# Hymba block: windowed attention beside gated delta rule, then squared-ReLU FFN

A Trainium2 kernel in Tile, and a series of changes to it. Each change is traced through the code, then its result is given.

The kernel projects the normalised input into attention and delta-rule operands with three-term float32r matmuls and spills queries, keys, values and gates to DRAM tiles. Python generators emit the work, and `interleave` always resumes the one with the smallest accumulated cost over weight. The first `interleave` runs most of the projections beside the delta recurrence; the second runs `attention()`, the rest of `delta` and the remaining value-projection steps. SBUF pages come from tagged pools with fixed slot counts, and dependence tracking in program order makes each load from a DRAM tile wait for the stores written ahead of it. TensorE multiplies into PSUM banks, ScalarE and VectorE evacuate them, GpSimd helps with SBUF work, and `out_proj` and `ffn` follow.

## The inputs

The reference program's inputs, by name, type and shape:

~~~text
x: float32 [1, 1024, 1024]
mix_norm_gain: float32 [1, 1024]
w_in: float32 [1, 1024, 3592]
att_q_gain: float32 [1, 64]
att_k_gain: float32 [1, 64]
rel_bias: float32 [1, 8, 513]
att_out_gain: float32 [1, 512]
dn_conv_w: float32 [1, 4, 1536]
dn_a_log: float32 [1, 4]
dn_dt_bias: float32 [1, 4]
dn_out_gain: float32 [1, 128]
w_out: float32 [1, 1024, 1024]
ffn_norm_gain: float32 [1, 1024]
w_ff1: float32 [1, 1024, 4096]
w_ff2: float32 [1, 4096, 1024]
~~~

## The kernel

This version passes the check below. Parts that the changes do not touch are left out, as marked.

~~~python
from contextlib import ExitStack
import concourse.bass as bass
import concourse.tile as tile
from concourse import bass_utils, mybir
from concourse.masks import make_identity
from concourse._compat import with_exitstack
F32 = mybir.dt.float32
F32R = mybir.dt.float32r
AF = mybir.ActivationFunctionType
ALU = mybir.AluOpType
AX = mybir.AxisListType
P = 128
SEQ = 1024
DM = 1024
NKT = DM // P
NT = SEQ // P
TH = 512
TPH = TH // P
ATT_H = 8
ATT_D = 64
MAX_REL = 256
DN_H = 4
CONV_K = 4
DFF = 4 * DM
FB = 512
EPS = 1e-6
NEG = -1.0e30
AQ, AK, AV = 0, 512, 1024
DQ, DK, DV = 1536, 2048, 2560
DG, DAB = 3072, 3584
WIN = 640
N_W = 10
ORDER = "OSMOSMFSOMOSMSL"
LATE = 2
EARLY = 5
RS = "a"
NV = 4
WV = 6
@with_exitstack
def hymba_kernel(
    ctx: ExitStack,
    tc: tile.TileContext,
    x: bass.AP,
    x_t: bass.AP,
    mix_gain: bass.AP,
    w_in: bass.AP,
    q_gain: bass.AP,
    k_gain: bass.AP,
    bias_win: bass.AP,
    att_gain: bass.AP,
    conv_w: bass.AP,
    a_log: bass.AP,
    dt_bias: bass.AP,
    dn_gain: bass.AP,
    w_out: bass.AP,
    ffn_gain: bass.AP,
    w_ff1: bass.AP,
    w_ff2: bass.AP,
    out: bass.AP,
):
    nc = tc.nc
    PS = bass.MemoryType.PSUM
    cpool = ctx.enter_context(tc.tile_pool(name="cpool", bufs=1))
    spool = ctx.enter_context(tc.tile_pool(name="spool", bufs=12))
    dram = ctx.enter_context(tc.tile_pool(name="dram", bufs=1, space=bass.MemoryType.DRAM))
    quarters = ctx.enter_context(tc.tile_pool(name="quarters", bufs=6))
    mixer = ctx.enter_context(ExitStack())
    slots = {"x": 2, "jq": 2, "jv": 2, "jg": 2, "raw": 2, "cv": 5, "pp": 7, "dk": 8, "wr": 3, "on": 2, "wh": N_W,
             "u": 24, "wl": N_W}
    pools = {tag: mixer.enter_context(tc.tile_pool(name="pool_" + tag, bufs=n)) for tag, n in slots.items()}
    mpool = mixer.enter_context(tc.tile_pool(name="mpool", bufs=1))
    ps_a = mixer.enter_context(tc.tile_pool(name="ps_a", bufs=3, space=PS))
    ps_t = mixer.enter_context(tc.tile_pool(name="ps_t", bufs=2, space=PS))
    ps_o = mixer.enter_context(tc.tile_pool(name="ps_o", bufs=1, space=PS))
    ps_d = mixer.enter_context(tc.tile_pool(name="ps_d", bufs=2, space=PS))
    def page(tag, name, dt=F32, w=512):
        return pools[tag].tile([P, w], dt, tag=tag, name=name, bufs=slots[tag])
    def quarter(name, dt=F32):
        return quarters.tile([P, 4 * 512], dt, tag="m", name=name, bufs=6)
    def q4(t):
        return t.rearrange("p (k c) -> p k c", k=4)
    def part(t, i):
        return t[:, i * 512:(i + 1) * 512]
    def small(st, name, n):
        return spool.tile([P, 16 if st == "t" else 8], F32, tag="sm" + st, name=name)[:, 0:n]
    def bank(pool, name):
        return pool.tile([P, 512], F32, tag="bk", name=name)
    def b4(ap):
        return ap.rearrange("p (a b) -> p a b", a=4)
    ident = cpool.tile([P, P], F32, name="ident")
    make_identity(nc, ident)
    tri_u = mpool.tile([P, P], F32, name="tri_u")
    tri_s = mpool.tile([P, P], F32, name="tri_s")
    ones = cpool.tile([P, P], F32, name="ones")
    nc.gpsimd.memset(ones, 1.0)
    for t, pat, cm, base in ((tri_u, 1, -1, 0), (tri_s, -1, 1, -1)):
        nc.gpsimd.affine_select(
            out=t, in_=ones, pattern=[[pat, P]], compare_op=ALU.is_ge,
            fill=0.0, base=base, channel_multiplier=cm,
        )
    tri_ur = mpool.tile([P, P], F32R, name="tri_ur")
    tri_sr = mpool.tile([P, P], F32R, name="tri_sr")
    nc.vector.tensor_copy(tri_ur, tri_u)
    nc.vector.tensor_copy(tri_sr, tri_s)
    mhalf = cpool.tile([P, 16], F32, name="mhalf")
    nc.gpsimd.memset(mhalf, -0.5)
    def rsqrt(st, ss, n, scale, eps, name, out=None):
        eng = nc.vector if st in RS else nc.gpsimd
        v = small(st, name + "_v", n)
        eng.tensor_scalar(v, ss, scale, eps, ALU.mult, ALU.add)
        y = small(st, name + "_y", n)
        nc.gpsimd.tensor_tensor(y, v, mhalf[:, 0:n], ALU.pow)
        t = small(st, name + "_t", n)
        r = small(st, name + "_r", n) if out is None else out
        eng.tensor_tensor(t, y, y, ALU.mult)
        if st in RS:
            nc.vector.scalar_tensor_tensor(t, t, -0.5, v, ALU.mult, ALU.mult)
            nc.vector.scalar_tensor_tensor(r, t, 1.5, y, ALU.add, ALU.mult)
            return r
        nc.gpsimd.tensor_tensor(t, t, v, ALU.mult)
        nc.gpsimd.tensor_scalar(t, t, -0.5, 1.5, ALU.mult, ALU.add)
        nc.gpsimd.tensor_tensor(r, y, t, ALU.mult)
        return r
    def split(src, hi, lo, hi_eng, lo_eng):
        if hi_eng is nc.scalar:
            nc.scalar.copy(hi, src)
        else:
            hi_eng.tensor_copy(hi, src)
        lo_eng.tensor_tensor(lo, src, hi.bitcast(F32), ALU.subtract)
    lo_turn = [0]
    def load_w(src, name, tags=("wh", "wl")):
        raw = page("wr", name + "_r")
        nc.sync.dma_start(out=raw, in_=src)
        hi = page(tags[0], name + "_h", F32R)
        lo = page(tags[1], name + "_l", F32R)
        lo_turn[0] += 1
        split(raw, hi, lo, nc.scalar, nc.gpsimd if lo_turn[0] % 2 else nc.vector)
        return hi, lo
    def mm3(ps, terms):
        n = 3 * len(terms)
        i = 0
        for (ah, al), (bh, bl) in terms:
            for a, b in ((ah, bh), (ah, bl), (al, bh)):
                nc.tensor.matmul(ps, a, b, start=(i == 0), stop=(i == n - 1))
                i += 1
    mgain = cpool.tile([P, NKT], F32, name="mgain")
    r_col = cpool.tile([P, NT], F32, name="r_col")
# ... lines 148 to 151 left out
    def load_xt(hf, k):
        raw = page("dk", f"xt{hf}{k}")
        nc.sync.dma_start(out=raw, in_=x_t[k, :, hf * TH:(hf + 1) * TH])
        if not hf and not k:
            nc.sync.dma_start(out=mgain, in_=mix_gain)
        hi, lo = u[hf][k]
# ... lines 158 to 169 left out
    def row_load(src, w, name):
        t = mpool.tile([P, w], F32, name=name)
        nc.sync.dma_start(out=t, in_=src.partition_broadcast(P))
        return t
    fgain = cpool.tile([P, NKT], F32, name="fgain")
    nc.sync.dma_start(out=fgain, in_=ffn_gain)
    gqk = mpool.tile([P, 3], F32, name="gqk")
# ... lines 177 to 180 left out
    again = mpool.tile([P, 4], F32, name="again")
# ... lines 182 to 186 left out
    cw = mpool.tile([P, 12, CONV_K], F32, name="cw")
    nc.sync.dma_start(out=cw, in_=conv_w)
    nc.vector.tensor_scalar(cw, cw, 0.5, None, ALU.mult)
    dng = mpool.tile([P, 1], F32, name="dng")
    nc.sync.dma_start(out=dng, in_=dn_gain)
    wab = mpool.tile([P, NKT, 8], F32, name="wab")
    nc.sync.dma_start(out=wab, in_=w_in[:, DAB:DAB + 8].rearrange("(k p) c -> p k c", p=P))
    wab2 = mpool.tile([P, NKT, 16], F32R, name="wab2")
    split(wab, wab2[:, :, 0:8], wab2[:, :, 8:16], nc.scalar, nc.vector)
    state = [mpool.tile([P, 4, P], F32, name=f"state{i}") for i in range(2)]
    nc.gpsimd.memset(state[0], 0.0)
    q_dr = dram.tile([NT, 64, 2, 2, 512], F32, name="q_dr")
    k_dr = dram.tile([4, 2, P, SEQ], F32, name="k_dr")
    v_dr = dram.tile([NT, P, 512], F32, name="v_dr")
    dq_dr = dram.tile([NT, P, 4, P], F32, name="dq_dr")
    dv_dr = dram.tile([NT, P, 4, P], F32, name="dv_dr")
    dg_dr = dram.tile([NT, P, 4, P], F32, name="dg_dr")
    a_dr = dram.tile([NT, P, 512], F32, name="a_dr")
    x_dr = dram.tile([NT * 4, 32, 4, 32], F32, name="x_dr")
    y_dr = dram.tile([NT * 4, 32, 4, 32], F32, name="y_dr")
    kt_dr = dram.tile([NT, P, 512], F32, name="kt_dr")
    h_dr = dram.tile([2, 2, P, 4, TH], F32, name="h_dr")
    f_dr = dram.tile([DFF // P, P, SEQ], F32, name="f_dr")
    mix = [[None, None], [None, None]]
    def row_scales(squares, hf, name, col, row):
        ps = bank(ps_t, f"{name}col{hf}")
        for q in range(TPH):
            for i, acc in enumerate(squares):
                nc.tensor.matmul(ps[:, q:q + 1], acc[:, q * P:(q + 1) * P], ones[:, 0:1], start=(i == 0),
                                 stop=(i == len(squares) - 1))
        rsqrt("a", ps[:, 0:TPH], TPH, 1.0 / DM, EPS, f"{name}{hf}", col)
        ps = bank(ps_t, f"{name}row{hf}")
        for q in range(TPH):
            nc.tensor.matmul(ps[:, q * P:(q + 1) * P], col[:, q:q + 1].broadcast_to([P, P]), ident,
                             start=True, stop=True)
        nc.scalar.copy(row, ps)
    def interleave(*gens, until=None):
        done = [0.0] * len(gens)
        live = set(range(len(gens)))
        while live:
            i = min(live, key=lambda k: done[k])
            g, w = gens[i]
            try:
                done[i] += next(g) / w
            except StopIteration:
                live.discard(i)
                if i == until:
                    return
    def load_block(col, name):
        return [load_w(w_in[k * P:(k + 1) * P, col:col + 512], f"{name}_{k}") for k in range(NKT)]
    def proj_T(u, w, ct, name):
        ps = bank(ps_a, name)
        s = slice(ct * P, (ct + 1) * P)
        mm3(ps, [((w[k][0][:, s], w[k][1][:, s]), u[k]) for k in range(NKT)])
        return ps
    def proj_N(u, w, t, name):
        ps = bank(ps_a, name)
        s = slice(t * P, (t + 1) * P)
        mm3(ps, [((u[k][0][:, s], u[k][1][:, s]), w[k]) for k in range(NKT)])
        return ps
    def silu2(y, dst, name):
        th = page("cv", name + "_th")
        nc.scalar.activation(th, y, AF.Tanh)
        nc.vector.scalar_tensor_tensor(dst, th, 1.0, y, ALU.add, ALU.mult)
    def spill(dst, hf, ct, src):
        nc.sync.dma_start(out=dst[4 * hf:4 * hf + 4, :, ct, :].rearrange("c p t -> p c t"), in_=b4(src))
    def first_proj(hf, pools):
        ps = [bank(p, f"dk{hf}{ct}_ps") for ct, p in enumerate(pools)]
        for k in range(NKT):
            (ah, al), (bh, bl) = w_dk[k], u[hf][k]
            for ct in range(len(ps)):
                s = slice(ct * P, (ct + 1) * P)
                for m, (a, b) in enumerate(((ah, bh), (ah, bl), (al, bh))):
                    nc.tensor.matmul(ps[ct], a[:, s], b, start=(k + m == 0), stop=(k == NKT - 1 and m == 2))
        return ps
    def delta_proj(u, col, base, name, dst, res=None, w=None, first=None):
        w = w or load_block(col, f"w{name}")
        tl = mpool.tile([P, 4, 3], F32, name=f"tl{name}")
# ... lines 265 to 296 left out
    def gate_proj(u):
        w = load_block(DG, "wg")
        for hf in range(2):
            for ct in range(4):
                n = f"g{hf}{ct}"
                ps = proj_T(u[hf], w, ct, n + "_ps")
                y = page("cv", n + "_y")
                nc.vector.scalar_tensor_tensor(y, ps, 0.5, r_row[hf], ALU.mult, ALU.mult)
                silu2(y, y, n)
                spill(dg_dr, hf, ct, y)
                yield 5200
    def ab_proj(u):
# ... lines 309 to 320 left out
        def s3(ap):
            return ap.rearrange("p (t c) -> p t c", c=4)
        lo, hi, a, b, m, g, e = (mpool.tile([P, 32], F32, name=f"ab_{k}") for k in ("lo", "hi", "a", "b", "m", "g", "e"))
# ... lines 324 to 335 left out
        beta = mpool.tile([P, 32], F32, name="beta")
# ... lines 337 to 342 left out
        edec = mpool.tile([P, 3, 32], F32, name="edec")
        nc.scalar.activation(edec.rearrange("p a b -> p (a b)"), dps[:, 0:96], AF.Exp)
        br, br2, nbr, ned = (mpool.tile([P, 32], F32, name=k) for k in ("br", "br2", "nbr", "ned"))
        nc.vector.tensor_scalar(ned, edec[:, 0, :], -1.0, None, ALU.mult)
        gh = mpool.tile([P, 32], F32R, name="gh")
        gl = mpool.tile([P, 32], F32, name="gl")
# ... lines 349 to 351 left out
    mark = mpool.tile([P, 1], F32, name="mark")
    def att_proj(u, col, kind):
        w = load_block(col, f"wa{kind}")
        for t in range(NT):
            n = f"a{kind}{t}"
            ps = proj_N(u[t // TPH], w, t % TPH, n + "_ps")
            if kind == "v":
                vs = page("raw", n + "_s", w=516)[:, 0:512]
                nc.scalar.mul(vs, ps, r_col[:, t:t + 1])
                nc.sync.dma_start(out=v_dr[t], in_=vs)
                if t == NV - 1:
                    nc.gpsimd.tensor_copy(mark, vs[:, 0:1])
                yield 5200
# ... lines 365 to 379 left out
            hi = page("on", n + "_h", F32R)
            lo = page("dk", n + "_l", F32R)
            if kind == "q":
                nc.scalar.mul(hi, tp, gqk[:, 2:3])
# ... lines 384 to 399 left out
    def bc_mask(m):
        return m.unsqueeze(1).broadcast_to([P, 4, P])
    def bc_row(s):
        return s.unsqueeze(2).broadcast_to([P, 4, P])
    def four(ps, lhs, rhs):
        for h in range(4):
            hs = slice(h * P, (h + 1) * P)
            nc.tensor.matmul(ps[:, hs], lhs(h, hs), rhs(h, hs), start=True, stop=True)
    def four_t(ps, src):
        for h in range(4):
            nc.tensor.transpose(ps[:, h * P:(h + 1) * P], src(h), ident)
    def head(t):
        return lambda h: t[:, h * P:(h + 1) * P]
    def decay(tag, n, ab, h4, msk, lhs, eng):
        g1 = page(tag, n + "g1", F32R)
        g2 = page(tag, n + "g2", F32R)
        eng.tensor_tensor(b4(g1), bc_mask(msk), bc_row(ab["gh"][:, h4]), ALU.mult)
        nc.gpsimd.tensor_tensor(b4(g2), bc_mask(msk), bc_row(ab["gl"][:, h4]), ALU.mult)
        dp = bank(ps_d, n + "d")
        nc.tensor.matmul(dp, lhs, g1, start=True, stop=False)
        nc.tensor.matmul(dp, lhs, g2, start=False, stop=True)
        L = page(tag, n)
        nc.scalar.activation(L, dp, AF.Exp)
        return L
    last_delta = [None]
    def sumsq(sq, st, tp, n):
        last_delta[0] = nc.scalar.activation(sq, tp, AF.Square).ins
        ss = small(st, n + "_ss", 4)
        nc.vector.tensor_reduce(ss, b4(sq), AX.X, ALU.add)
        return ss
    def delta_prep(kT, ab):
        for c in range(NT):
# ... lines 432 to 440 left out
            L = decay("pp", n + "_L", ab, h4, tri_s, tri_ur, nc.vector)
# ... lines 442 to 449 left out
            A = page("pp", n + "_A")
# ... lines 451 to 483 left out
    def delta_merge(c, res):
        n = f"m{c}"
        Ap, Yp, s1 = (page("pp", n + k) for k in ("_ab", "_yb", "_s1"))
        A, Y = b4(Ap), b4(Yp)
        X = s1[:, 384:512].rearrange("p (h e) -> p h e", h=4)
# ... lines 489 to 529 left out
    def delta_state(c, ab, kTs, Ys, D):
        n = f"c{c}"
        T = "dk" if c < EARLY else "wh" if c + 1 < NT else "jv"
# ... lines 533 to 554 left out
        Y = Ys.pop(c)
        four(pvn, lambda h, hs: Y[:, hs], lambda h, hs: rr[:, hs])
        vn = page(T, n + "_vn")
        nc.scalar.copy(vn, pvn)
        yield 900
        pq = bank(ps_d, n + "_pq")
        four(pq, lambda h, hs: dq[:, hs], lambda h, hs: S[:, h, :])
        o = page("cv", n + "_o")
        nc.vector.tensor_tensor(b4(o), b4(pq), bc_row(ab["edec"][:, 0, h4]), ALU.mult)
        yield 900
        pS = bank(ps_d, n + "_pS")
        four(pS, lambda h, hs: ktail[:, hs], lambda h, hs: vn[:, hs])
        for h in range(4):
            nc.vector.scalar_tensor_tensor(
                S2[:, h, :], S[:, h, :], ab["edec"][:, 2, 4 * c + h:4 * c + h + 1],
                pS[:, h * P:(h + 1) * P], ALU.mult, ALU.add)
        D[c] = dq, dg, vn, o
        yield 900
    def delta_out(c, ab, kTs, D):
        n = f"c{c}"
        T = "dk" if c < EARLY else "wh" if c + 1 < NT else "cv"
        h4 = slice(4 * c, 4 * c + 4)
        kT = kTs[c]
        dq, dg, vn, o = D.pop(c)
        Lt = decay(T, n + "_Lt", ab, h4, tri_u, tri_sr, nc.gpsimd)
        yield 450
        tp = bank(ps_d, n + "_tpq")
        four_t(tp, head(dq))
        nq = rsqrt("c", sumsq(tp, "c", tp, n + "q"), 4, 1.0, EPS, n + "q")
        qs = small("c", n + "_qs", 4)
        nc.gpsimd.tensor_scalar(qs, nq, P ** -0.5, None, ALU.mult)
        q2 = small("c", n + "_q2", 4)
        nc.gpsimd.tensor_tensor(q2, qs, qs, ALU.mult)
        yield 500
        mp = bank(ps_d, n + "_mt")
        four(mp, lambda h, hs: kT[:, hs], lambda h, hs: dq[:, hs])
        att = page(T, n + "_att")
        nc.vector.tensor_tensor(att, mp, Lt, ALU.mult)
        nc.gpsimd.tensor_tensor(b4(att), b4(att), bc_mask(tri_u), ALU.mult)
        yield 900
        po = bank(ps_d, n + "_po")
        four(po, lambda h, hs: att[:, hs], lambda h, hs: vn[:, hs])
        nc.vector.tensor_tensor(o, o, po, ALU.add)
        ss = sumsq(po, "c", o, n)
        nc.gpsimd.tensor_tensor(ss, ss, q2, ALU.mult)
        f = rsqrt("c", ss, 4, 1.0 / P, EPS, n)
        nc.gpsimd.tensor_tensor(f, f, qs, ALU.mult)
        nc.gpsimd.tensor_tensor(b4(o), b4(o), bc_row(f), ALU.mult)
        D[c] = o, dg
        yield 900
    def delta_fin(c, D):
        n = f"c{c}"
        o, dg = D.pop(c)
        tp = bank(ps_d, n + "_tpo")
        four_t(tp, head(o))
        if c % TPH == 0:
            mix[c // TPH][1] = quarter(f"mixd{c // TPH}")
        nc.vector.scalar_tensor_tensor(q4(mix[c // TPH][1])[:, :, (c % TPH) * P:(c % TPH + 1) * P], b4(tp), dng,
                                       b4(dg), ALU.mult, ALU.mult)
        yield 500
    def delta_all(ab, kTs):
        Ys, D = {}, {}
        merge = delta_merge(0, Ys)
        yield from merge
        merge = delta_merge(1, Ys)
        for c in range(NT + LATE):
            gens = dict(S=delta_state(c, ab, kTs, Ys, D) if c < NT else iter(()),
                        O=delta_out(c - 1, ab, kTs, D) if 0 < c <= NT else iter(()),
                        F=delta_fin(c - LATE, D) if c >= LATE else iter(()), M=merge)
            merge = delta_merge(c + 2, Ys) if c + 2 < NT else iter(())
            gens["L"] = merge
            for k in ORDER:
                cost = next(gens[k], None)
                if cost is not None:
                    yield cost
            for k in "SOFM":
                yield from gens[k]
    def attention():
        def bias_page(tag, name):
            b = page(tag, name)
            nc.gpsimd.tensor_copy(b[:, 0:1], mark)
            return b
        def load_new(g):
            for i in range(2):
                b = bias_page("u" if g else "on", f"biasn{g}{i}")
                h = 4 * g + 2 * i
                b2 = b.rearrange("p (a b) -> p a b", a=2)
                nc.sync.dma_start(out=b2, in_=bias_win[h:h + 2, :, 384:640].rearrange("h p c -> p h c"))
                nc.gpsimd.memset(b2[0:64, :, 192:256], NEG)
                new[g].append(b)
        def load_old(g):
            for i in range(4):
                b = bias_page("u", f"biaso{g}{i}")
                nc.sync.dma_start(out=b[:, 0:384], in_=bias_win[4 * g + i, :, 0:384])
                nc.gpsimd.memset(b[64:128, 0:64], NEG)
                old[g].append(b)
        def load_keys(g, hf):
            for i in range(4):
                h = 4 * g + i
                tag = (("u", "u"), ("dk", "wl")) if not g else (("dk", "wl"), ("dk", "dk"))
                k = page(tag[hf][i // 2], f"ks{g}{hf}{i}", F32R)
                nc.sync.dma_start(out=k.bitcast(F32), in_=k_dr[h // 2, h % 2, :, TH * hf:TH * hf + TH])
                keys[g][hf].append(k)
        def load_values(ts):
            for t in ts:
                tl = page("dk" if t < 2 else "wl", f"vt{t}")
                nc.gpsimd.tensor_copy(tl[:, 0:1], mark)
                nc.sync.dma_start(out=tl, in_=v_dr[t])
                vt.append(tl)
        def load_rest():
            load_values(range(4, NT))
            load_keys(1, 0)
            load_keys(1, 1)
        keys, old, new, vt = [[[], []], [[], []]], [[], []], [[], []], []
        load_keys(0, 0)
        load_new(0)
        load_values((0, 1))
        yield 0
        tiles, outs = {}, {}
        def start(g, t):
            n = f"t{g}{t}"
            T = dict(n=n, k0=max(0, t - 4))
            T["kb"] = max(0, t - 1)
            q = page("x", n + "_q", F32R, w=DM)
            qf = q.bitcast(F32)
            for r0 in (0, 64):
                nc.sync.dma_start(out=qf[r0:r0 + 64].rearrange("p (m c) -> p m c", m=2), in_=q_dr[t, :, :, g, :])
            T["q"] = q
            T["sums"] = small("t", n + "_sum", 8)
            T["nm"] = small("t", n + "_nm", 8)
            T["s"] = {}
            tiles[g, t] = T
        def product(g, T, i, bk, off, ka, kb):
            q = T["q"]
            cost = 0
            for hf in range(2):
                a, b = max(ka, 4 * hf), min(kb, 4 * hf + 4)
                if a >= b:
                    continue
                k = keys[g][hf][i]
                o = bk[:, off + (a - ka) * P:off + (b - ka) * P]
                c = slice((a - 4 * hf) * P, (b - 4 * hf) * P)
                nc.tensor.matmul(o, q[:, i * P:(i + 1) * P], k[:, c], start=True, stop=False)
                nc.tensor.matmul(o, q[:, 512 + i * P:512 + (i + 1) * P], k[:, c], start=False, stop=True)
                cost += max(214, (b - a) * 107)
            return cost
        def score(g, t, pp):
            T = tiles[g, t]
            n, k0, kb, nm = (T[k] for k in ("n", "k0", "kb", "nm"))
            wa, wb = (kb - k0) * P, (t + 1 - kb) * P
            cost = 0
            bk = bank(ps_a, f"{n}_sb{pp}")
            sb = page("u" if g or t > 1 else "wr", f"{n}_pb{pp}")
            for e in range(2):
                i = 2 * pp + e
                c = slice(e * 256 + 256 - wb, e * 256 + 256)
                cost += product(g, T, i, bk, c.start, kb, t + 1)
                nc.vector.tensor_tensor_reduce(sb[:, c], bk[:, c], new[g][pp][:, c], -1.0, 3.0e38,
                                               ALU.add, ALU.min, nm[:, 4 + i:5 + i])
            sa = [None, None]
            if wa:
                for e in range(2):
                    i = 2 * pp + e
                    bk = bank(ps_a, f"{n}_sa{i}")
                    cost += product(g, T, i, bk, 0, k0, kb)
                    sa[e] = page("u", f"{n}_pa{i}")
                    nc.vector.tensor_tensor_reduce(sa[e][:, 0:wa], bk[:, 0:wa], old[g][i][:, 384 - wa:384], -1.0,
                                                   nm[:, 4 + i:5 + i], ALU.add, ALU.min, nm[:, i:i + 1])
            for e in range(2):
                i = 2 * pp + e
                c = slice(e * 256 + 256 - wb, e * 256 + 256)
                m = nm[:, i:i + 1] if wa else nm[:, 4 + i:5 + i]
                nc.scalar.activation(sb[:, c], sb[:, c], AF.Exp, bias=m, scale=-1.0,
                                     accum_out=T["sums"][:, 4 + i:5 + i])
                if wa:
                    nc.scalar.activation(sa[e][:, 0:wa], sa[e][:, 0:wa], AF.Exp, bias=m, scale=-1.0,
                                         accum_out=T["sums"][:, i:i + 1])
            T["s"][pp] = sa, sb
            return cost
        def value(g, t, pp):
            T = tiles[g, t]
            n, k0, kb = (T[k] for k in ("n", "k0", "kb"))
            na, nb = kb - k0, t + 1 - kb
            if pp == 0:
                T["po"] = bank(ps_o, n + "_o")
            po = T["po"]
            sa, sb = T["s"].pop(pp)
            T["spare"] = sb
            tp = bank(ps_t, f"{n}_tpb{pp}")
            for e in range(2):
                for j in range(nb):
                    c = e * 256 + 256 - (nb - j) * P
                    nc.tensor.transpose(tp[:, c:c + P], sb[:, c:c + P], ident)
            tb = page("raw", f"{n}_tb{pp}", w=516)
            w3 = [t_[:, 0:512].rearrange("p (a b) -> p a b", a=2)[:, :, 256 - nb * P:256] for t_ in (tb, tp)]
            nc.scalar.copy(*w3)
            ta = [None, None]
            if na:
                for e in range(2):
                    i = 2 * pp + e
                    tp = bank(ps_t, f"{n}_tpa{i}")
                    for j in range(na):
                        js = slice(j * P, (j + 1) * P)
                        nc.tensor.transpose(tp[:, js], sa[e][:, js], ident)
                    ta[e] = page("u", f"{n}_ta{i}")
                    if e:
                        nc.vector.tensor_copy(ta[e][:, 0:na * P], tp[:, 0:na * P])
                    else:
                        nc.scalar.copy(ta[e][:, 0:na * P], tp[:, 0:na * P])
            for j in range(na + nb):
                for e in range(2):
                    h = 4 * g + 2 * pp + e
                    c = j * P if j < na else e * 256 + 256 - (na + nb - j) * P
                    nc.tensor.matmul(po[64 * e:64 * e + 64, pp * P:(pp + 1) * P], vt[k0 + j][:, 64 * h:64 * h + 64],
                                     (ta[e] if j < na else tb)[:, c:c + P], start=(j == 0), stop=(j == na + nb - 1))
            return (na + nb) * 650
        def finish(g, t):
            T = tiles.pop((g, t))
            n, sums, po = (T[k] for k in ("n", "sums", "po"))
            tot = small("t", n + "_tot", 4)
            if T["kb"] > T["k0"]:
                nc.vector.tensor_tensor(tot, sums[:, 0:4], sums[:, 4:8], ALU.add)
                nc.vector.reciprocal(tot, tot)
            else:
                nc.vector.reciprocal(tot, sums[:, 4:8])
            if not g:
                if t % TPH == 0:
                    on = quarter(n + "_on")
                    outs.update((t + i, part(on, i)) for i in range(TPH))
            o = outs[t]
            ot = T["spare"][:, 0:256]
            nc.scalar.copy(ot, po[:, 0:256])
            po = bank(ps_t, n + "_on")
            for pp in range(2):
                nc.tensor.transpose(po[:, pp * P:(pp + 1) * P], ot[:, pp * P:(pp + 1) * P], ident)
            nc.vector.tensor_tensor(o[:, g * 256:g * 256 + 256].rearrange("p (h d) -> p h d", d=ATT_D),
                                    po[:, 0:256].rearrange("p (h d) -> p h d", d=ATT_D),
                                    tot.unsqueeze(2).broadcast_to([P, 4, ATT_D]), ALU.mult)
            if g:
                ss = small("t", n + "_oss", 1)
                nc.scalar.activation(po, o, AF.Square, accum_out=ss)
                r = rsqrt("t", ss, 1, 1.0 / 512, EPS, n)
                nc.vector.tensor_scalar(o, o, r, None, ALU.mult)
            return 0
        def turn(t):
            o = outs.pop(t)
            tp = bank(ps_t, f"t{t}_tpo")
            four_t(tp, head(o))
            if t % TPH == 0:
                mix[t // TPH][0] = quarter(f"mixa{t // TPH}")
            nc.vector.tensor_tensor(q4(mix[t // TPH][0])[:, :, (t % TPH) * P:(t % TPH + 1) * P], b4(tp),
                                    bc_row(again), ALU.mult)
            return 500
        units = [(g, t, pp) for g in range(2) for t in range(NT) for pp in range(2)]
        lag, late = 1, 2
        for i in range(len(units) + lag + late):
            if i < len(units):
                g, t, pp = units[i]
                if pp == 0:
                    start(g, t)
                    if (g, t) == (0, 2):
                        load_old(0)
                        load_values((2, 3))
                        load_keys(0, 1)
                    if (g, t) == (0, 3):
                        load_rest()
                    if (g, t) == (0, 6):
                        load_new(1)
                        load_old(1)
                yield score(g, t, pp)
            if lag <= i < len(units) + lag:
                g, t, pp = units[i - lag]
                yield value(g, t, pp)
                if pp:
                    yield finish(g, t)
            if i >= lag + late:
                g, t, pp = units[i - lag - late]
                if g and pp:
                    yield turn(t)
    def out_proj():
        order = (4, 5, 6, 7, 0, 1, 2, 3)
        w, parts, R = [], [], {}
        def weights(j):
            w.append([None] * NKT)
            for k in order:
                w[j][k] = load_w(w_out[k * P:(k + 1) * P, j * 512:(j + 1) * 512], f"wo{j}_{k}",
                                 (("wh", "u"), ("u", "wl"))[j])
        def mixed(hf):
            parts.append([None] * NKT)
            low = [quarter(f"ml1{b}", F32R) for b in range(2)] if hf else None
            for k in order:
                src = part(mix[hf][k // 4], k % 4)
                hi = page("u" if hf else ("pp", "cv")[k // 4], f"mh{hf}{k}", F32R)
                lo = part(low[k // 4], k % 4) if hf else page("dk", f"ml{hf}{k}", F32R)
                split(src, hi, lo, nc.scalar, nc.vector)
                parts[hf][k] = hi, lo
        def rows(j, hf, acc):
            R[j, hf] = r = quarter(f"h{j}{hf}")
            for i in range(4):
                n = f"op{j}{hf}{i}"
                s = slice(i * P, (i + 1) * P)
                xt = page("wr", n + "_x")
                nc.sync.dma_start(out=xt, in_=x_t[4 * j + i, :, hf * TH:(hf + 1) * TH])
                ps = bank(ps_a, n)
                mm3(ps, [((w[j][k][0][:, s], w[j][k][1][:, s]), parts[hf][k]) for k in order])
                nc.vector.tensor_tensor(part(r, i), ps, xt, ALU.add)
                if i == 0 and acc is None:
                    acc = page("on", n + "_q")
                    nc.scalar.activation(acc, part(r, i), AF.Square)
                else:
                    sq = page("wh", n + "_q")
                    nc.scalar.activation(sq, part(r, i), AF.Square)
                    nc.gpsimd.tensor_tensor(acc, acc, sq, ALU.add)
            nc.sync.dma_start(out=h_dr[j, hf], in_=q4(r))
            return acc
        def norm(hf, acc, js):
            row = page("on", f"hr{hf}")
            row_scales([acc], hf, "h", r_col[:, TPH * hf:TPH * hf + TPH], row)
            for j in js:
                for i in range(4):
                    r = part(R[j, hf], i)
                    nc.vector.scalar_tensor_tensor(r, r, fgain[:, 4 * j + i:4 * j + i + 1], row, ALU.mult, ALU.mult)
        weights(0)
        with tc.issue_after(last_delta[0]):
            mixed(0)
        acc = rows(0, 0, None)
        weights(1)
        acc = rows(1, 0, acc)
        norm(0, acc, (0, 1))
        mixed(1)
        acc = rows(1, 1, None)
        acc = rows(0, 1, acc)
        norm(1, acc, (0, 1))
        return dict(b11=R[0, 0], b21=R[1, 0], b12=R[0, 1], b22=R[1, 1])
    def wide(t, i):
        return t[:, i * 1024:(i + 1) * 1024]
    def two(t):
        return t.rearrange("p (k c) -> p k c", k=2)
    def ff1(R, psw, pools):
        B = {}
        count = [0]
        def page2(tag, name, dt=F32):
            pool, n = pools[tag]
            return pool.tile([P, 1024], dt, tag=tag, name=name, bufs=n)
        def parts(src, name):
            count[0] += 1
            late = count[0] % 3 == 0
            hi = page2("h2" if late else "h", name + "_h", F32R)
            lo = page2("l2" if late else "l", name + "_l", F32R)
            split(src, hi, lo, nc.scalar, nc.vector)
            return hi, lo
        def uop(key):
            if key in B:
                return B[key]
            a, b, src = {"b11": (None, None, "b11"), "b21": (None, None, "b21"), "t1": ("b12", "b11", "b11"),
                         "t2": ("b22", "b11", "b11"), "b22": (None, None, "b22"), "t3": ("b22", "b12", "b12"),
                         "t4": ("b11", "b21", "b21")}[key]
            B[key] = []
            for i in range(2):
                t = wide(R[src], i)
                if a:
                    nc.vector.tensor_tensor(t, wide(R[a], i), wide(R[b], i), ALU.subtract)
# ... lines 917 to 921 left out
        def block(sb):
            def lw(tag, name, kh, c):
                t = page2(tag, f"{name}_{sb}")
                c0 = sb * FB + c * 256
                nc.sync.dma_start(out=t.rearrange("p (k c) -> p k c", k=4),
                                  in_=w_ff1[kh * 512:(kh + 1) * 512, c0:c0 + 256].rearrange("(k p) c -> p k c", p=P))
                return t
# ... lines 929 to 935 left out
            def product(name, src, key):
                n = f"{name}_{sb}"
                ps = psw.tile([P, 1024], F32, tag="bk", name=n)
                ah, al = parts(src, n + "a")
                bop = uop(key)
                for k in range(4):
                    bh, bl = bop[k]
                    for q in range(2):
                        s = slice(k * 256 + q * P, k * 256 + (q + 1) * P)
                        for m, (l, r) in enumerate(((ah, bh), (ah, bl), (al, bh))):
                            nc.tensor.matmul(part(ps, q), l[:, s], r, start=(k + m == 0), stop=(k == 3 and m == 2))
                return ps
            def emit(t, fh, th):
                nc.scalar.activation(t, t, AF.Relu)
                nc.scalar.activation(t, t, AF.Square)
                nc.scalar.dma_start(out=f_dr[sb * 4 + fh * 2:sb * 4 + fh * 2 + 2, :, th * TH:(th + 1) * TH].rearrange(
                    "q p t -> p q t"), in_=two(t))
# ... lines 953 to 957 left out
            if sb > 1:
                zz = quarter(f"zz{sb}")
            z11 = wide(zz, 0) if zz is not None else page2("ut4", f"z11_{sb}")
            nc.vector.tensor_tensor(z11, y1, ps, ALU.add)
            emit(z11, 0, 0)
# ... lines 963 to 974 left out
            ps = product("q3", a12, "b22")
            z12 = wide(zz, 1) if zz is not None else page2("ut4", f"z12_{sb}")
            nc.vector.tensor_tensor(z12, y5, ps, ALU.add)
            emit(z12, 0, 1)
# ... lines 979 to 993 left out
    def ff2(psw, pools):
        NK = 4
        y = {i: quarter(f"y{i}") for i in (1, 2, 3, 4, 5, 6)}
        def page2(tag, name, dt=F32):
            pool, n = pools[tag]
            return pool.tile([P, 1024], dt, tag=tag, name=name, bufs=n)
# ... lines 1000 to 1007 left out
        def product(name, prep):
            t = "AB"[side[0]]
            side[0] ^= 1
            ps = [psw.tile([P, 1024], F32, tag="bk", name=f"{name}{m}") for m in range(2)]
# ... lines 1012 to 1026 left out
        def store(x, j, hf):
            for m in range(2):
                nc.sync.dma_start(out=out[0, (4 * j + 2 * m) * P:(4 * j + 2 * m + 2) * P, hf * TH:(hf + 1) * TH].rearrange(
                    "(q p) t -> p q t", p=P), in_=two(x[m]))
# ... lines 1031 to 1034 left out
            def ld(tag, name, src):
                t = page2(tag, f"{name}_{kb}")
                nc.sync.dma_start(out=two(t), in_=src)
                return t
            def fq(tag, name, k, hf):
                return [ld(tag, f"{name}{i}", f_dr[k + 2 * i:k + 2 * i + 2, :, hf * TH:(hf + 1) * TH].rearrange(
                    "q p t -> p q t")) for i in range(2)]
            def wq(tag, name, k, j):
                return [ld(tag, f"{name}{i}", w_ff2[(k + 2 * i) * P:(k + 2 * i + 2) * P, j * 512:(j + 1) * 512].rearrange(
                    "(q p) c -> p q c", p=P)) for i in range(2)]
# ... lines 1045 to 1049 left out
            def accumulate(i, ps, op=ALU.add):
                for m in range(2):
                    if kb == 0 and i in (1, 6, 7):
                        nc.scalar.copy(y[i][m], ps[m])
                    else:
                        nc.vector.tensor_tensor(y[i][m], y[i][m], ps[m], op)
            def merge(eng, i, z):
                for m in range(2):
                    eng.tensor_tensor(y[i][m], y[i][m], y[z][m], ALU.add)
            tt = nc.vector.tensor_tensor
            def prep5(i):
                s1.append(page2("s1", f"s1{i}_{kb}"))
                tt(s1[i], a21[i], a22[i], ALU.add)
                tt(b11[i], b12[i], b11[i], ALU.subtract)
                return s1[i], b11[i]
            def prep3(i):
                tt(s1[i], s1[i], a11[i], ALU.subtract)
                tt(a12[i], a12[i], s1[i], ALU.subtract)
                return a12[i], b22[i]
            def prep6(i):
                tt(b11[i], b22[i], b11[i], ALU.subtract)
                return s1[i], b11[i]
            def prep7(i):
                tt(a21[i], a11[i], a21[i], ALU.subtract)
                tt(b12[i], b22[i], b12[i], ALU.subtract)
                return a21[i], b12[i]
            def prep4(i):
                tt(b21[i], b11[i], b21[i], ALU.subtract)
                return a22[i], b21[i]
# ... lines 1079 to 1100 left out
    def ffn(R):
        with ExitStack() as st:
            psw = st.enter_context(tc.tile_pool(name="psw", bufs=4, space=PS, reuse_waits="tile"))
            def stage(st, name, sizes):
                made = {}
                for tag, n in sizes.items():
                    p = st.enter_context(tc.tile_pool(name=f"{name}_{tag}", bufs=n, reuse_waits="tile"))
                    made[tag] = p, n
                return made
# ... lines 1110 to 1113 left out
    def first_steps(gen, n):
        for _ in range(n):
            yield next(gen)
    def chained(*gens):
        for g in gens:
            yield from g
# ... lines 1120 to 1127 left out
    row_scales(squares[1], 1, "r", r_col[:, 4:8], r_row[1])
    for _ in delta_proj(u, DK, 4, "dk", None, kT, w_dk, first):
        pass
    ab = ab_proj(u)
    values = att_proj(u, AV, "v")
    delta = chained(delta_prep(kT, ab), delta_all(ab, kT))
    interleave(
        (chained(delta_proj(u, DQ, 0, "dq", dq_dr), delta_proj(u, DV, 8, "dv", dv_dr), gate_proj(u),
                 att_proj(u, AK, "k"), att_proj(u, AQ, "q"), first_steps(values, NV)), 1.0),
        (delta, 0.4), until=0)
    interleave((attention(), 1.0), (delta, 2.0), (values, WV))
    R = out_proj()
    mixer.close()
    ffn(R)
_INS = ["x", "x_t", "mix_norm_gain", "w_in", "att_q_gain", "att_k_gain", "rel_bias", "att_out_gain",
        "dn_conv_w", "dn_a_log", "dn_dt_bias", "dn_out_gain", "w_out", "ffn_norm_gain",
        "w_ff1", "w_ff2"]
_OUTS = [((1, 1024, 1024), "float32")]
# ... lines 1146 to 1163 left out
def kernel(**inputs):
# ... lines 1165 to 1171 left out
    for name in _INS:
        a = _np.ascontiguousarray(_layout(name, _np.asarray(inputs["x" if name == "x_t" else name])))
        arrays[f"in_{name}_dram"] = a
        args.append(nc.dram_tensor(f"in_{name}_dram", a.shape, _mybir.dt.from_np(a.dtype), kind="ExternalInput").ap())
    for i, (shape, dtype) in enumerate(_OUTS):
        dt = _mybir.dt.from_np(_np.dtype(dtype))
        args.append(nc.dram_tensor(f"out_{i}_dram", shape, dt, kind="ExternalOutput").ap())
# ... lines 1179 to 1184 left out
~~~

## The check

Each version is built for the chip and then run in the instruction-level simulator with its race detector on. The run must end, and the outputs must be finite and agree with the reference within bounds. A version can fail by a data race (a PSUM bank conflict among them), a semaphore race, a deadlock, NaN or inf, wrong values, a read of memory that it has not written, or a refusal by the build. The simulator fills memory that was never written with NaN and refuses most reads of bytes that still belong to an earlier tile. Tile gives a tile its slot at its first write; tiles of one tag take their slots in the order in which the code first writes them, while other ready work may be reordered; a deadlock over slots is found when the kernel is built.

## Change 1, to the kernel above

This one passes the check and is taken as given; some later changes start from it.

~~~diff
--- before.py
+++ after.py
@@ -34,8 +34,8 @@
 LATE = 2
 EARLY = 5
 RS = "a"
-NV = 4
-WV = 6
+NV = 6
+WV = 2.5
 @with_exitstack
 def hymba_kernel(
     ctx: ExitStack,
@@ -651,7 +651,7 @@
         def load_keys(g, hf):
             for i in range(4):
                 h = 4 * g + i
-                tag = (("u", "u"), ("dk", "wl")) if not g else (("dk", "wl"), ("dk", "dk"))
+                tag = (("dk", "dk"), ("dk", "wl")) if not g else (("u", "wl"), ("dk", "dk"))
                 k = page(tag[hf][i // 2], f"ks{g}{hf}{i}", F32R)
                 nc.sync.dma_start(out=k.bitcast(F32), in_=k_dr[h // 2, h % 2, :, TH * hf:TH * hf + TH])
                 keys[g][hf].append(k)
@@ -662,6 +662,9 @@
                 nc.sync.dma_start(out=tl, in_=v_dr[t])
                 vt.append(tl)
         def load_rest():
+            load_old(0)
+            load_values((2, 3))
+            load_keys(0, 1)
             load_values(range(4, NT))
             load_keys(1, 0)
             load_keys(1, 1)
@@ -813,10 +816,6 @@
                 if pp == 0:
                     start(g, t)
                     if (g, t) == (0, 2):
-                        load_old(0)
-                        load_values((2, 3))
-                        load_keys(0, 1)
-                    if (g, t) == (0, 3):
                         load_rest()
                     if (g, t) == (0, 6):
                         load_new(1)
~~~

## Change 2, on top of change 1

~~~diff
--- before.py
+++ after.py
@@ -34,8 +34,8 @@
 LATE = 2
 EARLY = 5
 RS = "a"
-NV = 6
-WV = 2.5
+NV = 4
+WV = 6
 @with_exitstack
 def hymba_kernel(
     ctx: ExitStack,
@@ -651,7 +651,7 @@
         def load_keys(g, hf):
             for i in range(4):
                 h = 4 * g + i
-                tag = (("dk", "dk"), ("dk", "wl")) if not g else (("u", "wl"), ("dk", "dk"))
+                tag = (("u", "u"), ("dk", "wl")) if not g else (("dk", "wl"), ("dk", "dk"))
                 k = page(tag[hf][i // 2], f"ks{g}{hf}{i}", F32R)
                 nc.sync.dma_start(out=k.bitcast(F32), in_=k_dr[h // 2, h % 2, :, TH * hf:TH * hf + TH])
                 keys[g][hf].append(k)
~~~

The change restores NV = 4, WV = 6 and the original load_keys tags, leaving the combined load_rest call at (0, 2) as the difference from the printed kernel. Two things are to be checked: whether att_proj has issued the stores to v_dr[4] through v_dr[7] before load_rest reads them, and whether the dk and wl pages first written at (0, 2) get slots without a circular wait.

A value step adds 5200 / 6 to `done`, so t = 4 to 7 are issued at 0, 867, 1733 and 2600. Attention reaches (0, 2) at 4312: four scores of 428, then value costs 650, 650 and 1300. All four stores precede the loads, and each load waits for its store.

The eight `wl` weights have their last reader at 2600; behind it `load_rest` writes ten `wl` pages for ten slots. On `dk`, `vt[0]`, `vt[1]` and six keys fill eight slots; the last two keys of `keys[1][1]` follow those of `keys[0][1]` after (0, 7) and are first read at (1, 4).

An early delta chunk needs `_vn`, `_Lt` and `_att` together. The version it starts from passes while attention holds six `dk` slots from its first resume and eight from (0, 2), so no early chunk has pages within that span of 2 × 4312 delta cost. Two value steps fewer put delta 2 × 5200 × 0.4 = 4160 back, so (0, 2) falls inside the span and splits no chunk.

Verdict: it passes the check.

Result: the version passed the check.

## Change 3, on top of change 2

~~~diff
--- before.py
+++ after.py
@@ -35,7 +35,7 @@
 EARLY = 5
 RS = "a"
 NV = 4
-WV = 6
+WV = 2.5
 @with_exitstack
 def hymba_kernel(
     ctx: ExitStack,
~~~

The change lowers WV from 6 to 2.5, so the second interleave advances values less often against attention, with NV = 4 and load_rest at (0, 2). Two things are to be checked: whether all four remaining v_dr stores precede the load_values(range(4, NT)) reads in program order, and whether the wl pages first written at (0, 2) get slots while att_proj still needs its weights.

A value step now adds 5200 / 2.5 = 2080 to `done`, so t = 4, 5, 6 and 7 are issued at 0, 2080, 4160 and 6240. Attention reaches (0, 2) at 4312: four scores of 428, then value costs 650, 650 and 1300. `interleave` takes the smallest, and 4160 < 4312 < 6240. Three stores precede `load_rest`; the one to `v_dr[7]` does not. `load_values(range(4, NT))` reads `v_dr[7]` with no earlier write to wait for, and the store behind it is held until this read is done.

On `wl` the weights keep eight of ten slots until t = 7. Rows 2 and 3 take the free two, and the other eight pages wait. Step t = 7 needs a `ps_a` bank and a `raw` page; the attention work in front of it reads `keys[0][0]`, `vt[0]` and `vt[1]`, none of them on `wl`. So it runs, the weights release, and every page gets a slot.

The load into `vt[7]` then fetches a page of `v_dr` that nothing has written, and `value` at t = 7 multiplies with it.

Verdict: it produces NaN or inf.

Result: the version produced NaN or inf.

~~~text
NonfiniteError: v_dr_293 has 65536 nan elements, 100%
~~~

## Change 4, on top of change 1

~~~diff
--- before.py
+++ after.py
@@ -651,7 +651,7 @@
         def load_keys(g, hf):
             for i in range(4):
                 h = 4 * g + i
-                tag = (("dk", "dk"), ("dk", "wl")) if not g else (("u", "wl"), ("dk", "dk"))
+                tag = (("u", "u"), ("dk", "wl")) if not g else (("dk", "wl"), ("dk", "dk"))
                 k = page(tag[hf][i // 2], f"ks{g}{hf}{i}", F32R)
                 nc.sync.dma_start(out=k.bitcast(F32), in_=k_dr[h // 2, h % 2, :, TH * hf:TH * hf + TH])
                 keys[g][hf].append(k)
~~~

The change restores the original load_keys tags, while NV = 6, WV = 2.5 and the combined load_rest call at (0, 2) stay. Two things are to be checked: whether the u pages of load_keys(0, 0) and the dk and wl pages of load_rest get slots without a circular wait, and whether v_dr[6] and v_dr[7] are written before load_rest reads them.

`load_keys(0, 0)` writes four `u` pages. `proj_N` reads `u[t // TPH]`, so u[0] has its last value step at t = 3, in the first `interleave`; the remaining steps 6 and 7 take only a `ps_a` bank and a `raw` page. `load_rest` writes ten `wl` pages for ten slots. On `dk`, `vt[0]`, `vt[1]` and six keys fill eight slots; the last two keys of `keys[1][1]` take those of `keys[0][1]` after (0, 7), and (1, 4) reads them first. Tags change no cost, so delta stands where it does in the version it starts from. There eight attention pages fill `dk` by `load_keys(0, 1)`, which leaves no slot for a chunk split by that line, and that version passes, so none is split there; here four are held at it, and the rest of the same `load_rest` call fills the eight.

A value step adds 5200 / 2.5, so t = 6 and 7 are issued at 0 and 2080. Attention calls `load_rest` at 4312: four scores of 428 and value costs 650, 650 and 1300. Both stores, and the last reads of the `wl` weights, stand ahead of the loads, and each load waits for its store.

Verdict: it passes the check.

Result: the version passed the check.
